# A change to a kernel

A Trainium2 kernel in raw Bass. Each change is traced through the code before it is run; then its result is given, and at the end why.

## The inputs

From the reference program:

~~~python
D_MODEL = 1024
BATCH = 1
SEQ = 256
DEPTH = 1
CHUNK = 64
Q_BLOCK = 128
EPS = 1e-6
MLA_HEADS = 8
QK_NOPE = 64
QK_ROPE = 32
QK_HEAD = QK_NOPE + QK_ROPE
V_HEAD = 64
Q_LORA = 256
KV_LORA = 128
ROPE_THETA = 10000.0
LRU_WIDTH = 1024
LRU_BLOCKS = 8
LRU_BW = LRU_WIDTH // LRU_BLOCKS
CONV_WIDTH = 4
LRU_C = 8.0
PEER_HEADS = 8
N_KEYS = 128
N_EXPERTS = N_KEYS * N_KEYS
PEER_DKEY = 256
PEER_HALF = PEER_DKEY // 2
PEER_TOPK = 16
TOKEN_BLOCK = 128
IN_COLS = Q_LORA + KV_LORA + QK_ROPE + 2 * LRU_WIDTH + 2 * D_MODEL
IN_SPLITS = [Q_LORA, Q_LORA + KV_LORA, Q_LORA + KV_LORA + QK_ROPE,
             Q_LORA + KV_LORA + QK_ROPE + LRU_WIDTH,
             Q_LORA + KV_LORA + QK_ROPE + 2 * LRU_WIDTH]
N_HEADS_ATTN = 8
HEAD_DIM = 64
ATTN_WIDTH = N_HEADS_ATTN * HEAD_DIM
MOBA_BLOCK = 256
MOBA_TOPK = 3
Q_CHUNK = 32
ROPE_THETA_2 = 500000.0
ROT_DIM = HEAD_DIM // 4
CONV_WIDTH_2 = 512
CONV_K = 3
N_BRANCH = 2
N_GROUPS = 4
EXPERTS_PER_GROUP = 8
TOPK_IN_GROUP = 2
N_MOD = 6
def setup_inputs(seed=0):
    out = dict(first_inputs(seed))
    for name, value in second_inputs(seed + 1).items():
        if name != "x":
            out[name + "_2"] = value
    return out
def setup_inputs(seed=0):
    import zlib
    import numpy as np
    out = dict(_drawn_inputs(seed))
    spreads = {}
    factors = {'norm1_g': 6.223,
     'q_a_norm_g': 8.0,
     'kv_a_norm_g': 8.0,
     'q_norm_g': 8.0,
     'k_norm_g': 8.0,
     'conv_b': 4.096,
     'b_rg': 8.0,
     'b_ig': 7.972,
     'norm2_g': 15.865,
     'g_norm1_2': 5.715,
     'g_norm2_2': 28.944,
     'g_q_2': 64.0,
     'g_k_2': 64.0,
     'conv_b_2': 64.0,
     'b_rg_2': 64.0,
     'b_re_2': 64.0}
    for name, (base, spread) in spreads.items():
        noise = np.random.default_rng([zlib.crc32(name.encode()), seed]).standard_normal(out[name].shape)
        drawn = base * np.exp(spread * noise) if base else spread * noise
        out[name] = __import__('jax').numpy.asarray(drawn.astype(out[name].dtype))
    for name, factor in factors.items():
        out[name] = (out[name] * factor).astype(out[name].dtype)
    return out
~~~

## The kernel

This version passes the check below. Parts that the changes do not touch are left out, as marked.

~~~python
import math
from contextlib import ExitStack
import numpy as np
import concourse.bass as bass
from concourse import mybir
from concourse.alu_op_type import AluOpType as ALU
F32 = mybir.dt.float32
I32 = mybir.dt.int32
U32 = mybir.dt.uint32
ACT = mybir.ActivationFunctionType
AX = mybir.AxisListType
P = 128
T = 256
TT = T // P
D = 1024
DC = D // P
EPS = 1e-6
# ... lines 18 to 52 left out
def slabs_layout():
    def wide(*names):
        return [(name, SLAB) for name in names]
    out = wide("ada0", "ada1", "ada2", "ada3") + [("in_small", 8 * (QC + KVC + KRC))] + wide("in_lx0", "in_lx1")
# ... lines 57 to 63 left out
def slab_of(a, name):
    def block(w, n0, n1):
        return w[:, n0:n1].reshape(-1, P, n1 - n0).transpose(1, 0, 2).reshape(P, -1)
    A0 = QC + KVC + KRC
    if name == "in_small":
# ... lines 69 to 88 left out
def constants():
# ... lines 90 to 92 left out
    parts.append(("ident", (p == j)))
    parts.append(("ones", np.ones((P, P))))
# ... lines 95 to 115 left out
        at += a.shape[1]
    return where, np.ascontiguousarray(np.concatenate([np.asarray(a, np.float32) for _, a in parts], 1))
def attention_plan(tag, fill):
    out = [(f"{tag}qT{i}", "A" if i % 2 else "D", []) for i in range(8)]
    out.append((f"{tag}S0", "D", []))
    for h in range(HEADS):
        if h + 1 < HEADS:
            out.append((f"{tag}S{h + 1}", "D", []))
        if h < HEADS - 1:
            out += fill.get(h, [])
        if h == 4:
            out.append((f"{tag}O0", "D", []))
        out.append((f"{tag}PT{h}", "A", []))
        if h == 5:
            out.append((f"{tag}AT0", "A", []))
    out += fill.get(HEADS - 1, [])
    out += [(f"{tag}O1", "D", [])] + fill.get(HEADS, []) + [(f"{tag}AT1", "A", [])] + fill.get(HEADS + 1, [])
    return out
def first_fill():
    fill = {h: [(f"mg{4 + h}", "A", [f"in_mg{2 + h // 2}"] if h % 2 else [])] for h in range(4)}
    for i, h in enumerate((4, 5, 6, 7)):
        fill[h] = [(f"yl{i}", "D", [f"o_lru{i // 2}"] if i % 2 else [])]
    return fill
def second_fill():
    fill = {h: [(f"zc{h}", "D", ["in2_5"] if h else [])] for h in range(2)}
    for i in range(8):
# ... lines 142 to 148 stand in the diff
    pl += [(f"lr{i}", "A", ["gates"] if i == 7 else []) for i in range(8)]
    pl += [(f"lg{i}", "A", [f"in_lg{i // 2}"] if i % 2 else []) for i in range(4)]
    pl += [(f"mg{i}", "A", [f"in_mg{i // 2}"] if i % 2 else []) for i in range(4)]
# ... lines 152 to 163 stand in the diff
    pl += [(f"zx{i}", "A", ["in2_3"] if i else []) for i in range(2)]
    pl += [(f"zb{i}", "A", ["in2_4"] if i else []) for i in range(2)]
    pl += attention_plan("b", second_fill())
# ... lines 167 to 173 stand in the diff
def bank_plan(plan):
    banks, turn = [], 0
    tail = {"rt0": 4, "rt1": 5, "hu0": 0, "hu1": 1, "hu2": 2, "hu3": 3, "pos": 7, "cnt": 6}
    for name, _, _ in plan:
        if name in tail:
            banks.append(tail[name])
        elif name[:2] in ("ht", "acc"[:2]) and name[-1] in "0123" and name[:-1] in ("ht", "acc"):
            banks.append(int(name[-1]))
        elif name[:2] in ("pq", "sc") and name[2:].isdigit():
            banks.append(4 + turn % 4)
            turn += 1
        else:
            banks.append(len(banks) % 8)
    before, last = [], {}
    for n, b in enumerate(banks):
        before.append(last.get(b))
        last[b] = n
    return banks, before
def build(nc, g, out):
    ctx = ExitStack()
    with ctx:
        program(nc, g, out, ctx)
def program(nc, g, out, ctx):
    COL, NCOL = columns_layout()
    ROW, NROWV = rows_layout()
    CST = constants()[0]
# ... lines 200 to 202 left out
    def sem(name):
        return ctx.enter_context(nc.semaphore(name))
    slabs = sb("weight_slabs", [P, NSLOT, SLAB])
    rows = sb("gathered_rows", [P, 4, 2 * D])
    xT = sb("xT", [P, DC, T])
    hT = sb("hT", [P, DC, T])
# ... lines 209 to 212 left out
    amul = sb("amul", [P, 4, DC])
    crow = sb("silu_c_rows", [P, D])
    var = sb("var", [P, 512])
    std = sb("std", [P, 512])
    rst = sb("rstd", [P, 512])
    newt = sb("newton", [P, 512])
# ... lines 219 to 222 left out
    zero = sb("zero", [P, P])[:, :]
# ... lines 224 to 240 left out
    ident, ones = K("ident"), K("ones")
# ... lines 242 to 255 left out
    NORMS = {n: i + 1 for i, n in enumerate(("n1", "lora", "aqk", "n2", "n3", "bqk", "n4"))}
# ... lines 257 to 270 left out
    MOE_SLOT = [cycle[(len(late) + q) % NSLOT] for q in range(6)]
    SL += [("moe2_w1", SLAB)] + [(f"moe{e}_{w}", SLAB) for e in range(2) for w in ("w1", "w3", "w2")] + [("moe2_w3", SLAB)]
    A0 = QC + KVC + KRC
    for q in range(6):
        slot_of[f"moe{q // 3}_{('w1', 'w3', 'w2')[q % 3]}"] = MOE_SLOT[q]
    slot_of["moe2_w1"], slot_of["moe2_w3"] = NSLOT, NSLOT + 1
    SLAB_AT = {name: n for n, (name, _) in enumerate(SL)}
    SLOT = [slot_of[name] for name, _ in SL]
    slab_before, last_in = [], {}
    for n, (name, _) in enumerate(SL):
        slab_before.append(last_in.get(SLOT[n]))
        last_in[SLOT[n]] = name
    slab_done = {s: n for n, (_, _, done) in enumerate(PLAN) for s in done}
    loads_of_slot, slab_value = [0] * (NSLOT + 2), []
    for n in range(len(SL)):
        loads_of_slot[SLOT[n]] += 16
        slab_value.append(loads_of_slot[SLOT[n]])
    m0, m1, m2, m3, m4, m5 = MOE_SLOT
    BLOCK_SLOTS = [(m0, m1, m2), (m3, m4, m5), (NSLOT, NSLOT + 1, m0), (m1, m2, m3), (m4, m5, m0), (m1, m2, m3)]
    block_value = [[slab_value[SLAB_AT[f"moe{b}_{w}"]] if b < 2 or (b == 2 and w != "w2") else loads_of_slot[BLOCK_SLOTS[b][q]] + 16
                    for q, w in enumerate(("w1", "w3", "w2"))] for b in range(4)]
    pair_base = [max(block_value[b][q] for b in range(4) for q in range(3) if BLOCK_SLOTS[b][q] == m) for m in range(NSLOT)]
    DOTTED = [f"ada{i}" for i in range(12)] + [f"bda{i}" for i in range(12)]
    slab_loaded = [sem(f"slab{i}_loaded") for i in range(NSLOT + 2)]
    x_in, consts_in, extras_in = sem("x_in"), sem("consts_in"), sem("extras_in")
    c_in, dots_done = sem("c_row_in"), sem("slab_dots_done")
# ... lines 297 to 303 stand in the diff
    lora_sq, lora_ready = sem("lora_squares"), sem("lora_ready")
    lam_exp = sem("lambda_exp")
    lru_const = sem("lru_constants")
    conv_ready = sem("conv_ready")
    gate_val = sem("gate_value")
    decay_ready, decay_sq = sem("decay_ready"), sem("one_minus_a2")
    input_scale = sem("input_scale")
    lru_root = sem("lru_root")
    rec_ready = sem("rec_ready")
    qk_in, qk_square, qk_ready = sem("qk_in"), sem("qk_square"), sem("qk_ready")
    bias_ready, exp_ready = sem("max_ready"), sem("exp_ready")
    y_ready, x_ready, x_part = sem("y_ready"), sem("x_ready"), sem("x_part_ready")
    stored = sem("stored")
    best_ready, best_exp = sem("best_ready"), sem("best_exp")
    gate_ready, dot_ready, act_value = sem("gate_ready"), sem("dot_ready"), sem("expert_act_value")
    index_ready = sem("expert_index_ready")
    row_in = [sem(f"row{k}_gathered") for k in range(NROW)]
    row_free = [sem(f"row{k}_free") for k in range(NROW)]
    route_step = sem("route_step")
    diag_ready = sem("diag_ready")
    routed_ready, route_exp = sem("routed_ready"), sem("route_exp")
    assign_ready, table_ready = sem("assignment_ready"), sem("block_table_ready")
    m_w13, m_x4, m_fold, m_xt = sem("moe_w13_done"), sem("moe_picked"), sem("moe_hidden_folded"), sem("moe_x_folded")
    m_pwt, m_w2, m_comb = sem("moe_place_turned"), sem("moe_w2_done"), sem("moe_combined")
    pick_ready, x4_out, xt_out = sem("moe_pick_ready"), sem("moe_x4_out"), sem("moe_xt_out")
    hp_out, silu_out, hid_ready = sem("moe_hp_out"), sem("moe_silu_out"), sem("moe_hidden_ready")
# ... lines 330 to 337 left out
    cq = rows_flat[:, 6400:6912].rearrange("p (c t) -> p c t", c=2)
# ... lines 339 to 348 left out
    rot = [newt[:, 256:512]] + [rows_flat[:, 5632 + 256 * i:5888 + 256 * i] for i in range(3)]
# ... lines 350 to 360 left out
    sqx = view(4120, 2048, "p (c t) -> p c t", c=DC)
# ... lines 362 to 424 left out
    outT = hT[:, :, :]
# ... lines 426 to 428 left out
    def _(sp):
        sp.dma_start(crow[:, :], g["c_row"].partition_broadcast(P)).then_inc(c_in, 16)
        for n, (name, words) in enumerate(SL):
# ... lines 432 to 435 left out
            if name == "ada1":
                sp.dma_start(xT[:, :, :], g["xT"]).then_inc(x_in, 16)
# ... lines 438 to 495 left out
    def _(pe):
        def begin(name):
            n = INDEX[name]
            if BEFORE[n] is not None:
                wait_emptied(pe, PLAN[BEFORE[n]][0])
            return ps[BANK[n]]
        def slab(name):
            n = SLAB_AT[name]
            pe.wait_ge(slab_loaded[SLOT[n]], slab_value[n])
            return slabs[:, SLOT[n], :]
        def done(ins):
            ins.then_inc(chunk_ready, 1)
        def feature_pair(name, w, f0, rhs, nk, fresh=None):
            b = begin(name)
            for t in range(2):
                for k in range(nk):
                    if fresh is not None and t == 0:
                        pe.wait_ge(h_ready, DC * fresh + k + 1)
                    last = nc.tensor.matmul(b[:, t * T:(t + 1) * T], w[:, k, f0 + t * P:f0 + (t + 1) * P],
                                            rhs(k) if callable(rhs) else rhs[:, k, :], start=(k == 0), stop=(k == nk - 1))
            done(last)
        def turn4(name, src, ready=None):
            b = begin(name)
            if ready:
                pe.wait_ge(*ready)
            for q in range(4):
                last = nc.tensor.transpose(b[:, q * P:(q + 1) * P], src(q), ident)
# ... lines 523 to 532 stand in the diff
                t, grp = divmod(i, 4)
                b = begin(f"{tag}qT{i}")
                pe.wait_ge(qk_ready, 2 * nth + 2)
                qk = qk1 if hd == HD1 else qk2
                for j in range(4):
                    last = nc.tensor.transpose(b[0:hd, j * P:(j + 1) * P], qk[:, t, grp * 4 + j, :], ident)
                done(last)
            def scores(h):
                b = begin(f"{tag}S{h}")
                q, k = qkT[0:hd, h, :], qkT[0:hd, HEADS + h, :]
                nc.tensor.matmul(b[:, 0:P], q[:, 0:P], k[:, 0:P], start=True, stop=True)
                done(nc.tensor.matmul(b[:, P:P + T], q[:, P:T], k, start=True, stop=True))
            wait_emptied(pe, f"{tag}qT6")
            wait_emptied(pe, f"{tag}qT7")
            def weighted(grp):
                b = begin(f"{tag}O{grp}")
                wait_emptied(pe, f"{tag}PT{4 * grp + 3}")
                for j in range(4):
                    hh = 4 * grp + j
                    pt = ptb[:, hh % 4, :]
                    vh = [vv[:, t, hh * HV:(hh + 1) * HV] for t in range(TT)]
                    nc.tensor.matmul(b[:, j * HV:(j + 1) * HV], pt[:, 0:P], vh[0], start=True, stop=True)
                    o1 = b[:, T + j * HV:T + (j + 1) * HV]
                    nc.tensor.matmul(o1, pt[:, P:2 * P], vh[0], start=True, stop=False)
                    last = nc.tensor.matmul(o1, pt[:, 2 * P:3 * P], vh[1], start=False, stop=True)
                done(last)
            def turn_heads(grp):
                wait_emptied(pe, f"{tag}O{grp}")
                turn4(f"{tag}AT{grp}", lambda q: att[:, q % 2, (2 * grp + q // 2) * P:(2 * grp + q // 2 + 1) * P])
            scores(0)
            for h in range(HEADS):
                if h + 1 < HEADS:
                    scores(h + 1)
                if h < HEADS - 1:
                    fill(h)
                if h == 4:
                    weighted(0)
                b = begin(f"{tag}PT{h}")
                pe.wait_ge(exp_ready, 2 * (HEADS * nth + h + 1))
                for q in range(3):
                    last = nc.tensor.transpose(b[:, q * P:(q + 1) * P], pb[:, h % 2, q * P:(q + 1) * P], ident)
                done(last)
                if h == 5:
                    turn_heads(0)
            fill(HEADS - 1)
            weighted(1)
            fill(HEADS)
            turn_heads(1)
            fill(HEADS + 1)
            wait_emptied(pe, f"{tag}AT1")
        pe.wait_ge(consts_in, 32)
        sum_squares("ss1", 0)
        w = slab3(8, A0)(slab("in_small"))
        feature_pair("cq", w, 0, hT, DC, fresh=0)
        b = begin("ckr")
        for k in range(DC):
            nc.tensor.matmul(b[:, 0:T], w[:, k, QC:QC + KVC], hT[:, k, :], start=(k == 0), stop=(k == DC - 1))
        for t in range(TT):
            for k in range(DC):
                last = nc.tensor.matmul(b[:, T + t * KRC:T + (t + 1) * KRC], hT[:, k, t * P:(t + 1) * P],
                                        w[:, k, QC + KVC:A0], start=(k == 0), stop=(k == DC - 1))
        done(last)
        feature_pair("lx0", slab3(8, 512)(slab("in_lx0")), 0, hT, DC)
        b = begin("sscq")
        pe.wait_ge(lora_sq, 1)
        nc.tensor.matmul(b[:, 0:T], ones, lsq[:, 0, :], start=True, stop=False)
        nc.tensor.matmul(b[:, 0:T], ones, lsq[:, 1, :], start=False, stop=True)
        done(nc.tensor.matmul(b[:, T:2 * T], ones, lsq[:, 2, :], start=True, stop=True))
        for i in range(1, 4):
            feature_pair(f"lx{i}", slab3(8, 512)(slab(f"in_lx{i // 2}")), T * (i % 2), hT, DC)
        pe.wait_ge(lora_ready, 1)
        s = slab("qkv")
        wq = slab3(2, 768)(s)
        for t in range(TT):
            for i in range(2):
                b = begin(f"qp{t}{i}")
                for k in range(2):
                    last = nc.tensor.matmul(b[:, 0:384], cq[:, k, t * P:(t + 1) * P], wq[:, k, i * 384:(i + 1) * 384],
                                            start=(k == 0), stop=(k == 1))
                done(last)
        for t in range(TT):
            for i in range(2):
                b = begin(f"kv{t}{i}")
                done(nc.tensor.matmul(b[:, :], ckv[:, t * P:(t + 1) * P], s[:, 1536 + i * 512:2048 + i * 512],
                                      start=True, stop=True))
        s = slab("gates")
        for c in range(DC):
            b = begin(f"lr{c}")
# ... lines 621 to 624 left out
            done(last)
        for i in range(4):
            feature_pair(f"lg{i}", slab3(8, 512)(slab(f"in_lg{i // 2}")), T * (i % 2), hT, DC)
        for i in range(4):
            feature_pair(f"mg{i}", slab3(8, 512)(slab(f"in_mg{i // 2}")), T * (i % 2), hT, DC)
        def beside(h):
            if h < 4:
                feature_pair(f"mg{4 + h}", slab3(8, 512)(slab(f"in_mg{2 + h // 2}")), T * (h % 2), hT, DC)
# ... lines 633 to 642 left out
        sum_squares("ss2", 1)
        def query(h, a=0, z=2 * DC):
            w = slab3(8, 512)(slab(f"w_query{h // 2}"))
            b = begin(f"pq{h}") if a == 0 else bank(f"pq{h}")
            for q in range(a, z):
# ... lines 648 to 651 left out
                last = nc.tensor.matmul(b[:, p * T:(p + 1) * T], w[:, k, f0:f0 + P], hT[:, k, :], start=(k == 0), stop=(k == DC - 1))
            if z == 2 * DC:
                done(last)
        def key_scores(h):
            keys = slab3(16, P)(slab("keys"))
            wait_emptied(pe, f"pq{h}")
            b = begin(f"sc{h}")
# ... lines 659 to 663 left out
            done(last)
        query(0)
        def turn_tokens(i):
            t, half = divmod(i, 2)
            turn4(f"ht{i}", lambda q: hT[:, 4 * half + q, t * P:(t + 1) * P])
# ... lines 669 to 675 left out
        pe.wait_ge(zero_ready, 1)
        for i in range(4):
            wait_emptied(pe, f"ht{i}")
            nc.tensor.matmul(ps[i][:, :], zero, cst[:, 0:512], start=True, stop=False)
# ... lines 680 to 698 left out
        for i in range(4):
            done(nc.tensor.matmul(ps[i][:, :], zero, cst[:, 0:512], start=False, stop=True))
        sum_squares("ss3", 2)
        def token_tile(name, slab_name, t, fresh=None):
            w = slab3(8, 512)(slab(slab_name))
            b = begin(name)
            for k in range(DC):
                if fresh is not None:
                    pe.wait_ge(h_ready, DC * fresh + k + 1)
                last = nc.tensor.matmul(b[:, :], hT[:, k, t * P:(t + 1) * P], w[:, k, :], start=(k == 0), stop=(k == DC - 1))
            done(last)
# ... lines 710 to 712 left out
        for n, kind in enumerate(("zx", "zb")):
            for i in range(2):
                feature_pair(f"{kind}{i}", slab3(8, 512)(slab(f"in2_{3 + n}")), T * i, hT, DC)
        def beside(h):
            if h < 2:
                feature_pair(f"zc{h}", slab3(8, 512)(slab("in2_5")), T * h, hT, DC)
            else:
                feature_pair(f"zg{h - 2}", slab3(8, 512)(slab(f"in2_{6 + (h - 2) // 2}")), T * (h % 2), hT, DC)
# ... lines 721 to 731 left out
        sum_squares("ss4", 3)
        rt = [begin(f"rt{t}") for t in range(TT)]
        for k in range(DC):
            pe.wait_ge(h_ready, 24 + k + 1)
            for t in range(TT):
                last = nc.tensor.matmul(rt[t][:, 0:NROUTE], hT[:, k, t * P:(t + 1) * P], wroute[:, k, :], start=(k == 0), stop=(k == DC - 1))
                if k == DC - 1:
                    done(last)
        for i in range(4):
            t, half = divmod(i, 2)
            turn4(f"hu{i}", lambda q, t=t, half=half: hT[:, 4 * half + q, t * P:(t + 1) * P])
        for c in range(4):
            wait_emptied(pe, f"hu{c}")
            nc.tensor.matmul(ps[c][:, :], zero, cst[:, 0:512], start=True, stop=False)
        pe.wait_ge(assign_ready, 1)
        b = begin("pos")
        before = K("before")
        nc.tensor.matmul(b[:, 0:32], before, assign[:, 0, :], start=True, stop=True)
        nc.tensor.matmul(b[:, 32:64], before, assign[:, 1, :], start=True, stop=False)
        done(nc.tensor.matmul(b[:, 32:64], ones, assign[:, 0, :], start=False, stop=True))
        b = begin("cnt")
        nc.tensor.matmul(b[:, 0:32], ones, assign[:, 0, :], start=True, stop=False)
        done(nc.tensor.matmul(b[:, 0:32], ones, assign[:, 1, :], start=False, stop=True))
# ... lines 755 to 778 left out
        def expert_block(n1, par, slots, values, first=False):
# ... lines 780 to 782 left out
            pe.wait_ge(xt_out, n1)
            pe.wait_ge(y0_out, n1)
# ... lines 785 to 792 left out
            pe.wait_ge(pick_ready, n1 + 1)
            pe.wait_ge(y1_out, n1)
            pick_tokens(1 - par)
            if not first:
                pe.wait_ge(placeT_out, n1)
                combine(1 - par)
            pe.wait_ge(hp_out, n1)
            pe.wait_ge(hid_ready, n1)
# ... lines 801 to 803 left out
            pe.wait_ge(place_ready, n1)
            for t in range(TT):
                last = nc.tensor.transpose(Db[:, t * P:(t + 1) * P], place[:, t, :], ident)
            last.then_inc(m_pwt, 1)
            pe.wait_ge(x4_out, n1 + 1)
            fold_x()
            pe.wait_ge(hid_ready, n1 + 1)
# ... lines 811 to 829 left out
        for c in range(4):
            last = nc.tensor.matmul(ps[c][:, :], zero, cst[:, 0:512], start=False, stop=True)
        last.then_inc(m_comb, 1)
    @block.scalar
    def _(act):
        A = nc.scalar.activation
        def take(name):
            act.wait_ge(chunk_ready, INDEX[name] + 1)
            return bank(name)
        def freed(ins):
            ins.then_inc(emptied["A"], 1)
# ... lines 841 to 845 left out
        def root(n, width):
            act.wait_ge(var_ready, n)
            A(std[:, 0:width], var[:, 0:width], ACT.Sqrt).then_inc(std_ready, 1)
        def modulated(n):
            shift = mod[:, n // 2, 24 * (n % 2):24 * (n % 2) + DC]
            for c in range(DC):
                act.wait_ge(scaled_ready, DC * n + c + 1)
                A(hT[:, c, :], hT[:, c, :], ACT.Identity, bias=shift[:, c:c + 1]).then_inc(h_ready, 1)
        def squares(n):
            for i in range(4):
                act.wait_ge(x_part, 4 * (n - 1) + i + 1)
                A(sqx[:, 2 * i:2 * i + 2, :], xT[:, 2 * i:2 * i + 2, :], ACT.Square).then_inc(square_ready, 1)
        def qk_squares(tag, hd, nth):
# ... lines 859 to 863 left out
            root(NORMS[f"{tag}qk"], 32)
        def attention_rest(tag, hd, nth, fill):
            scale = hd ** -0.5
            for i in range(1, 8, 2):
                t, grp = divmod(i, 4)
                b = take(f"{tag}qT{i}")
                freed(A(qkT[0:hd, grp * 4:grp * 4 + 4, t * P:(t + 1) * P],
                        b[0:hd, :].rearrange("p (h t) -> p h t", h=4), ACT.Copy))
            def soft_head(h):
                act.wait_ge(bias_ready, HEADS * nth + h + 1)
                for t, (a, z) in enumerate(((0, P), (P, 3 * P))):
                    A(pb[:, h % 2, a:z], sm[:, h % 2, a:z], ACT.Exp, bias=nmax[:, h, t:t + 1], scale=scale,
                      accum_out=rsum[:, t, h:h + 1]).then_inc(exp_ready, 1)
            def heads_turned(grp):
                b = take(f"{tag}AT{grp}")
                freed(A(attT[:, 2 * grp:2 * grp + 2, :], b[:, :].rearrange("p (c t) -> p c t", c=2), ACT.Copy))
            soft_head(0)
            for h in range(HEADS):
                if h + 1 < HEADS:
                    soft_head(h + 1)
                if h < HEADS - 1:
                    fill(h)
                freed(A(ptb[:, h % 4, :], take(f"{tag}PT{h}")[:, 0:3 * P], ACT.Copy))
                if h == 5:
                    heads_turned(0)
            fill(HEADS - 1)
            fill(HEADS)
            heads_turned(1)
            fill(HEADS + 1)
        act.wait_ge(c_in, 16)
# ... lines 894 to 900 stand in the diff
        A(trig[:, 5, :], trig[:, 3, :], ACT.Sin).then_inc(trig_done, 1)
        act.wait_ge(lru_const, 1)
        A(small[:, 2, :], small[:, 1, :], ACT.Exp).then_inc(lam_exp, 1)
        root(NORMS["lora"], 512)
        for t in range(TT):
            for i in range(2):
                b = take(f"qp{t}{i}")
                freed(A(qk1[:, t, 4 * i:4 * i + 4, :], b[:, 0:384].rearrange("p (h d) -> p h d", h=4), ACT.Copy))
        act.wait_ge(lru_const, 2)
        for c in range(DC):
            act.wait_ge(conv_ready, DC)
            b = take(f"lr{c}")
            A(dec[:, c, :], b[:, 0:T], ACT.Exp, bias=small[:, 8, c:c + 1], scale=-1.0)
            freed(A(lxm[:, c, :], b[:, T:2 * T], ACT.Tanh, bias=small[:, 9, c:c + 1], scale=0.5))
        qk_squares("a", HD1, 0)
        for c in range(DC):
            act.wait_ge(gate_val, c + 1)
            act.wait_ge(input_scale, c + 1)
            A(lxm[:, c, :], dec[:, c, :], ACT.Tanh, scale=small[:, 6, c:c + 1]).then_inc(decay_ready, 1)
            A(dec[:, c, :], dec[:, c, :], ACT.Exp, scale=small[:, 7, c:c + 1]).then_inc(decay_ready, 1)
        for i in range(4):
            freed(A(gate[:, 2 * i:2 * i + 2, :], take(f"lg{i}")[:, :].rearrange("p (c t) -> p c t", c=2), ACT.Gelu_apprx_tanh))
        act.wait_ge(decay_sq, DC)
        A(lxm[:, :, :], lxm[:, :, :], ACT.Sqrt, scale=0.25).then_inc(lru_root, 1)
        def merge_gate(i):
            freed(A(merge[:, 2 * i:2 * i + 2, :], take(f"mg{i}")[:, :].rearrange("p (c t) -> p c t", c=2), ACT.Tanh, scale=0.5))
        for i in range(4):
            merge_gate(i)
        act.wait_ge(rec_ready, 1)
        attention_rest("a", HD1, 0, lambda h: merge_gate(4 + h) if h < 4 else None)
# ... lines 931 to 937 stand in the diff
                act.wait_ge(chunk_ready, INDEX[f"sc{h - 2}"] + 1)
            freed(A(qT[:, h % 2, :], take(f"pq{h}")[:, :], ACT.Copy))
        def scores_out(h):
            freed(A(sc[:, h, :], take(f"sc{h}")[:, :], ACT.Copy))
        def soft(m):
            act.wait_ge(best_ready, m + 1)
            A(gsoft[:, m, :], gsoft[:, m, :], ACT.Exp, accum_out=gsum[:, m, 0:1]).then_inc(best_exp, 1)
        query_out(0)
        for i in range(2):
            freed(A(htok[:, i // 2, (i % 2) * 512:(i % 2 + 1) * 512], take(f"ht{i}")[:, :], ACT.Copy))
        scores_out(0)
        for i in (2, 3):
            freed(A(htok[:, i // 2, (i % 2) * 512:(i % 2 + 1) * 512], take(f"ht{i}")[:, :], ACT.Copy))
        query_out(1)
        scores_out(1)
        soft(0)
        soft(1)
        for m in range(NPAIR):
            act.wait_ge(gate_ready, m + 1)
            for r in range(TOPK):
                n = m * TOPK + r
                k, col = r % NROW, n % 32
                j, h = n % (2 * TOPK), m // 2 + 2
                if h < PH and j == 2 * DC + 2:
                    query_out(h)
                if h < PH and j == 2 * DC + 6:
                    scores_out(h)
                act.wait_ge(dot_ready, n + 1)
                link(A(gact[:, col:col + 1], dots[:, col:col + 1], ACT.Gelu_apprx_tanh))
                link(A(wexp[:, col:col + 1], gact[:, col:col + 1], ACT.Copy, scale=gsoft[:, m, r:r + 1]))
                if n >= NROW:
                    act.wait_ge(row_free[k], n // NROW)
                A(diag[:, k, :], ident, ACT.Copy, scale=wexp[:, col:col + 1]).then_inc(diag_ready, 1)
# ... lines 971 to 977 stand in the diff
        for t in range(TT):
            freed(A(vv[:, t, :], take(f"zv{t}")[:, :], ACT.Copy))
        qk_squares("b", HD2, 1)
        for dst, kind in ((zx, "zx"), (zb, "zb")):
            for i in range(2):
                freed(A(dst[:, 2 * i:2 * i + 2, :], take(f"{kind}{i}")[:, :].rearrange("p (c t) -> p c t", c=2), ACT.Copy))
        def branch_gate(h):
            if h >= 2:
                i = h - 2
# ... lines 987 to 993 stand in the diff
        act.wait_ge(routed_ready, 1)
        A(gexp4[:, :, :], logit[:, :, 0:4], ACT.Exp).then_inc(route_exp, 1)
        act.wait_ge(routed_ready, 2)
        A(gate2v[:, :, 1:2], gate2v[:, :, 0:1], ACT.Exp).then_inc(route_exp, 1)
        act.wait_ge(m_xt, 1)
        A(xts[:, 0, :, :, :], ps[7][:, T:2 * T].rearrange("p (c a s) -> p c a s", c=4, a=2), ACT.Copy).then_inc(xt_out, 1)
        def expert_block(n1, par):
            act.wait_ge(m_w13, n1)
            A(hps[:, :], ps[4][:, :], ACT.Copy).then_inc(hp_out, 1)
            act.wait_ge(m_fold, n1)
            act.wait_ge(hid_ready, n1)
            A(sil[:, :, :], ps[6][:, 0:T].rearrange("p (c a s) -> p c a s", c=4, a=2)[:, :, 0, :], ACT.Silu)\
                .then_inc(silu_out, 1)
            act.wait_ge(m_xt, n1 + 1)
            A(xts[:, 1 - par, :, :, :], ps[7][:, T:2 * T].rearrange("p (c a s) -> p c a s", c=4, a=2), ACT.Copy)\
                .then_inc(xt_out, 1)
            A(placeT[:, par, :], ps[7][:, 0:T], ACT.Copy).then_inc(placeT_out, 1)
            act.wait_ge(m_w2, n1 * 2 - 1)
            A(y4s[:, par, 0:512], ps[4][:, :], ACT.Copy).then_inc(y0_out, 1)
        for b in range(4):
            expert_block(b + 1, b % 2)
        act.wait_ge(table_ready, 1)
        npair = act.value_load(npair_sb[0:1, :], min_val=NEXP // 2, max_val=(NEXP + OVER) // 2)
        with act.Fori(2, npair) as i:
            for par in range(2):
# ... lines 1019 to 1030 left out
                nc.gpsimd.indirect_dma_start(
                    out=row_at[k], out_offset=None, in_=g["expert_uv"],
                    in_offset=bass.IndirectOffsetOnAxis(ap=eidx[:, m, r:r + 1], axis=0)).then_inc(row_in[k], 16)
    @block.vector
    def _(dve):
        V = nc.vector
        steps = [0]
        def link(ins):
            steps[0] += 1
            ins.then_inc(dve_step, 1)
            dve.wait_ge(dve_step, steps[0])
        def take(name):
            dve.wait_ge(chunk_ready, INDEX[name] + 1)
            return bank(name)
        def freed(name, ins):
            ins.then_inc(emptied["D"], 1)
            dve.wait_ge(emptied["D"], evacs("D", INDEX[name]))
        def pair(b, n=2):
            return b[:, :].rearrange("p (c t) -> p c t", c=n)
        def inverse_root(n, width):
            v, s, r, w = var[:, 0:width], std[:, 0:width], rst[:, 0:width], newt[:, 0:width]
            dve.wait_ge(std_ready, n)
            link(V.reciprocal(r, s))
            link(V.tensor_tensor(w, r, r, ALU.mult))
            link(V.tensor_tensor(w, w, v, ALU.mult))
            link(V.tensor_scalar(w, w, -0.5, 1.5, ALU.mult, ALU.add))
# ... lines 1057 to 1069 stand in the diff
            link(V.scalar_tensor_tensor(out=amul[:, n, :], in0=mod[:, b, 24 * k + 8:24 * k + 16], scalar=1.0, in1=C(gname),
                                        op0=ALU.add, op1=ALU.mult))
        def slab_dots(name):
            n = SLAB_AT[name]
            b, at = (0, 4 * int(name[3:])) if name[0] == "a" else (1, 4 * int(name[3:]))
            dve.wait_ge(silu_ready, 1 + b)
            dve.wait_ge(slab_loaded[SLOT[n]], slab_value[n])
            for q in range(4):
                w = slabs[:, SLOT[n], q * D:(q + 1) * D]
                ins = V.tensor_tensor_reduce(out=w, in0=w, in1=crow[:, :], scale=1.0, scalar=0.0, op0=ALU.mult, op1=ALU.add,
                                             accum_out=mod[:, b, at + q:at + q + 1])
            ins.then_inc(dots_done, 1)
            dve.wait_ge(dots_done, DOTTED.index(name) + 1)
        def mod_bias(b, r):
            a0 = COL["b_ada_2" if b else "b_ada"][0] + 16 * r
            link(V.tensor_tensor(mod[:, b, 16 * r:16 * r + 16], mod[:, b, 16 * r:16 * r + 16], cols[:, a0:a0 + 16], ALU.add))
            if r == 1:
                link(V.tensor_scalar(mod[:, b, 16:24], mod[:, b, 16:24], 0.5, None, ALU.mult))
        def qk_var(tag, hd, nth):
            sq = sq1 if hd == HD1 else sq2
            dve.wait_ge(qk_square, 2 * nth + 2)
            for t in range(TT):
                ins = V.tensor_reduce(out=var[:, 16 * t:16 * t + 16], in_=sq[:, t, :, :], axis=AX.X, op=ALU.add)
            link(ins)
            V.tensor_scalar(var[:, 0:32], var[:, 0:32], 1.0 / hd, EPS, ALU.mult, ALU.add).then_inc(var_ready, 1)
            dve.wait_ge(var_ready, NORMS[f"{tag}qk"])
        def qk_norm(tag, hd, nth, t, r0, half, cos, sin, gq, gk):
            qk = (qk1 if hd == HD1 else qk2)[:, t, :, :]
            link(V.tensor_tensor(qk, qk, rst[:, 16 * t:16 * t + 16].unsqueeze(2).to_broadcast([P, 16, hd]), ALU.mult))
# ... lines 1099 to 1110 left out
            V.nop().then_inc(qk_ready, 1)
        def attention(tag, hd, nth, bound, fill):
            scale = hd ** -0.5
            for i in range(0, 8, 2):
                t, grp = divmod(i, 4)
                b = take(f"{tag}qT{i}")
                freed(f"{tag}qT{i}", V.tensor_copy(qkT[0:hd, grp * 4:grp * 4 + 4, t * P:(t + 1) * P],
                                                   b[0:hd, :].rearrange("p (h t) -> p h t", h=4)))
            def head_in(h):
# ... lines 1120 to 1123 left out
                freed(f"{tag}S{h}", V.tensor_tensor(s, take(f"{tag}S{h}")[:, 0:3 * P], bound, ALU.min))
# ... lines 1125 to 1135 left out
        def heads_out(tag, nth, grp):
            dve.wait_ge(exp_ready, 2 * (HEADS * nth + 4 * grp + 4))
            link(V.reciprocal(rinv[:, :, 4 * grp:4 * grp + 4], rsum[:, :, 4 * grp:4 * grp + 4]))
            b = take(f"{tag}O{grp}")
            freed(f"{tag}O{grp}", V.tensor_tensor(
# ... lines 1141 to 1143 left out
        def merge_first(name, i, gates):
            freed(name, V.scalar_tensor_tensor(out=yT[i], in0=gates, scalar=1.0, in1=pair(take(name)), op0=ALU.add, op1=ALU.mult))
        def merge_second(name, i, gates):
            tmp = ytmp[:, i % 2, :].rearrange("p (c t) -> p c t", c=2)
            freed(name, V.scalar_tensor_tensor(out=tmp, in0=gates, scalar=1.0, in1=pair(take(name)), op0=ALU.add, op1=ALU.mult))
            link(V.tensor_tensor(yT[i], yT[i], tmp, ALU.add))
        def residual(name, b, i):
            bk = take(f"{name}{i}")
            for q in range(2):
                c = 2 * i + q
                ins = V.scalar_tensor_tensor(out=xT[:, c, :], in0=bk[:, q * T:(q + 1) * T], scalar=mod[:, b, 16 + c:17 + c],
                                             in1=xT[:, c, :], op0=ALU.mult, op1=ALU.add)
            freed(f"{name}{i}", ins)
            V.nop().then_inc(x_part, 1)
        V.memset(zero, 0.0).then_inc(zero_ready, 1)
# ... lines 1159 to 1162 left out
        stream_norm(0, "ss1", "n1")
# ... lines 1164 to 1195 left out
        V.nop().then_inc(trig_arg, 1)
# ... lines 1197 to 1205 left out
        link(V.scalar_tensor_tensor(out=q, in0=q, scalar=1.0, in1=z, op0=ALU.add, op1=ALU.mult))
        link(V.tensor_scalar(small[:, 10, :], small[:, 10, :], 0.0, None, ALU.max))
        link(V.scalar_tensor_tensor(out=q, in0=q, scalar=2.0, in1=small[:, 10, :], op0=ALU.mult, op1=ALU.add))
        link(V.tensor_scalar(small[:, 6, :], q, 8.0, None, ALU.mult))
        link(V.tensor_scalar(small[:, 7, :], q, -8.0, None, ALU.mult))
        V.nop().then_inc(lru_const, 1)
        freed("cq", V.tensor_copy(cq[:, :, :], pair(take("cq"))))
        b = take("ckr")
        V.tensor_copy(ckv, b[:, 0:T])
        freed("ckr", V.tensor_copy(krope[:, :, :], b[:, T:T + 64].rearrange("p (t r) -> p t r", t=TT)))
        link(V.tensor_tensor(lsq[:, 0:2, :], cq[:, :, :], cq[:, :, :], ALU.mult))
        V.tensor_tensor(lsq[:, 2, :], ckv, ckv, ALU.mult).then_inc(lora_sq, 1)
        def lru_in(i):
            freed(f"lx{i}", V.tensor_copy(lx[:, 2 * i:2 * i + 2, 3:3 + T], pair(take(f"lx{i}"))))
        lru_in(0)
        def conv(c):
            dst = xc[:, c, :]
            link(V.tensor_scalar(dst, lx[:, c, 0:T], C("conv_w", c), C("conv_b", c), ALU.mult, ALU.add))
            for j in range(1, 4):
                ins = V.scalar_tensor_tensor(out=dst, in0=lx[:, c, j:j + T], scalar=C("conv_w", 8 * j + c), in1=dst,
# ... lines 1226 to 1229 left out
        b = take("sscq")
        V.tensor_scalar(var[:, 0:T], b[:, 0:T], 1.0 / QC, EPS, ALU.mult, ALU.add)
        freed("sscq", V.tensor_scalar(var[:, T:2 * T], b[:, T:2 * T], 1.0 / KVC, EPS, ALU.mult, ALU.add))
        V.nop().then_inc(var_ready, 1)
        conv(0)
        conv(1)
        inverse_root(NORMS["lora"], 512)
        for k in range(2):
            V.scalar_tensor_tensor(out=cq[:, k, :], in0=cq[:, k, :], scalar=C("q_a_norm_g", k), in1=rst[:, 0:T],
                                   op0=ALU.mult, op1=ALU.mult)
        V.scalar_tensor_tensor(out=ckv, in0=ckv, scalar=C("kv_a_norm_g", 0), in1=rst[:, T:2 * T],
# ... lines 1241 to 1245 left out
        for t in range(TT):
            for i in range(2):
                b = take(f"kv{t}{i}")[:, :].rearrange("p (h d) -> p h d", h=4)
                V.tensor_copy(qk1[:, t, 8 + 4 * i:12 + 4 * i, 0:HV], b[:, :, 0:HV])
                freed(f"kv{t}{i}", V.tensor_copy(vv[:, t, T * i:T * (i + 1)].rearrange("p (h d) -> p h d", h=4), b[:, :, HV:2 * HV]))
# ... lines 1251 to 1263 left out
        inverse_root(NORMS["aqk"], 32)
# ... lines 1265 to 1292 left out
        V.nop().then_inc(y_ready, 1)
# ... lines 1294 to 1296 left out
        stream_norm(1, "ss2", "n2")
        scaled(1)
        def route(m, part):
            n = [0 if part == 0 else 7]
            def then(ins, plain=False):
# ... lines 1302 to 1304 left out
                if plain:
                    V.tensor_copy(carrier, zero[:, 0:1])
# ... lines 1307 to 1329 left out
        def second_half(m, then, top16):
# ... lines 1331 to 1335 left out
            for q in range(2):
                ins = V.tensor_tensor(hot[:, q, :, :], bhalff[:, q, :].unsqueeze(2).to_broadcast([P, TOPK, TOPK]),
                                      K("iota32")[:, 0:TOPK].unsqueeze(1).to_broadcast([P, TOPK, TOPK]), ALU.is_equal)
            then(ins)
            for q in range(2):
                ins = V.tensor_tensor(hot[:, q, :, :], hot[:, q, :, :], itopf[:, q, :].unsqueeze(1).to_broadcast([P, TOPK, TOPK]), ALU.mult)
# ... lines 1342 to 1375 left out
        for i in range(4):
            b = take(f"acc{i}")
            for q in range(2):
                c = 2 * i + q
                ins = V.scalar_tensor_tensor(out=xT[:, c, :], in0=b[:, q * T:(q + 1) * T], scalar=mod[:, 0, 40 + c:41 + c],
                                             in1=xT[:, c, :], op0=ALU.mult, op1=ALU.add)
            freed(f"acc{i}", ins)
            V.nop().then_inc(x_part, 1)
        stream_norm(2, "ss3", "n3")
# ... lines 1385 to 1388 left out
        for t in range(TT):
            freed(f"zk{t}", V.tensor_copy(qk2[:, t, 8:16, :], take(f"zk{t}")[:, :].rearrange("p (h d) -> p h d", h=8)))
            wait_emptied(dve, f"zq{t}")
            V.nop().then_inc(qk_in, 1)
        slab_dots("bda6")
        qk_var("b", HD2, 1)
        inverse_root(NORMS["bqk"], 32)
# ... lines 1396 to 1402 left out
        def beside(h):
            if h < 2:
                freed(f"zc{h}", V.tensor_tensor(cx[:, 2 * h:2 * h + 2, 2:2 + T], pair(take(f"zc{h}")), zx[:, 2 * h:2 * h + 2, :], ALU.mult))
# ... lines 1406 to 1424 left out
        V.nop().then_inc(y_ready, 1)
        for i in range(4):
            residual("xp", 1, i)
        stream_norm(3, "ss4", "n4")
# ... lines 1429 to 1432 left out
        for s in (y0_out, y1_out, placeT_out, hid_ready, m_pwt):
            V.nop().then_inc(s, 1)
        a0 = ROW["b_rg_2"][0]
        for t in range(TT):
            freed(f"rt{t}", V.tensor_tensor(logit[:, t, :], take(f"rt{t}")[:, 0:NROUTE], rowv[:, a0:a0 + NROUTE], ALU.add))
# ... lines 1438 to 1458 left out
        V.nop().then_inc(assign_ready, 1)
        V.tensor_tensor(gate2v[:, :, 0:1], top8[:, 1, :, 1:2], top8[:, 1, :, 0:1], ALU.subtract).then_inc(routed_ready, 1)
        freed("pos", V.scalar_tensor_tensor(out=kplus[:, :, :], in0=take("pos")[:, 0:64].rearrange("p (t n) -> p t n", t=TT), scalar=-KEY_OUT,
# ... lines 1462 to 1470 left out
        freed("cnt", V.tensor_copy(cntv, take("cnt")[:, 0:32]))
# ... lines 1472 to 1474 left out
        link(V.tensor_reduce(out=gate2v[:, :, 2:3], in_=gexp4[:, :, :], axis=AX.X, op=ALU.add))
        link(V.scalar_tensor_tensor(out=gate2v[:, :, 3:4], in0=gate2v[:, :, 1:2], scalar=1.0, in1=gate2v[:, :, 2:3], op0=ALU.add, op1=ALU.mult))
# ... lines 1477 to 1482 left out
        def overflow_experts():
# ... lines 1484 to 1486 left out
            link(V.tensor_tensor_scan(out=cum, data0=ones[:, 0:32], data1=extra, initial=0.0, op0=ALU.mult, op1=ALU.add))
# ... lines 1488 to 1509 left out
        def expert_block(n1, par, here, ahead):
            dve.wait_ge(m_pwt, n1)
# ... lines 1512 to 1514 left out
            dve.wait_ge(m_x4, n1 + 1)
            V.tensor_copy(x4s, ps[5][:, :]).then_inc(x4_out, 1)
            dve.wait_ge(silu_out, n1)
# ... lines 1518 to 1520 left out
            dve.wait_ge(m_w2, n1 * 2)
# ... lines 1522 to 1529 left out
        V.nop().then_inc(table_ready, 1)
# ... lines 1531 to 1536 left out
        for c in range(DC):
            ins = V.scalar_tensor_tensor(out=outT[:, c, :], in0=ps[c // 2][:, (c % 2) * T:(c % 2 + 1) * T], scalar=mod[:, 1, 40 + c:41 + c],
                                         in1=xT[:, c, :], op0=ALU.mult, op1=ALU.add)
        ins.then_inc(x_ready, 1)
def kernel(**inputs):
# ... lines 1542 to 1555 left out
    arrays = {
        "xT": a["x"][0].T.reshape(DC, P, T).transpose(1, 0, 2),
# ... lines 1558 to 1581 left out
~~~

## The check

Each version is built for the chip and then run in the instruction-level simulator with its race detector on. The run must end, and the outputs must be finite and agree with the reference within bounds. A version can fail by a data race, a semaphore race, a deadlock, NaN or inf, wrong values, a read of memory that it has not written, or a refusal by the build. The simulator fills memory that was never written with NaN and refuses most reads of bytes that still belong to an earlier tile.

## Change 1, to the kernel above

~~~diff
--- before.py
+++ after.py
@@ -142,7 +142,7 @@
         fill[2 + i] = [(f"zg{i}", "A", [f"in2_{6 + i // 2}"] if i % 2 else [])]
     return fill
 def make_plan():
-    pl = [("ss1", "D", []), ("cq", "D", []), ("ckr", "D", ["in_small"]), ("lx0", "D", []), ("sscq", "D", [])]
+    pl = [("ss1", "D", []), ("ss1r", "D", []), ("cq", "D", []), ("ckr", "D", ["in_small"]), ("lx0", "D", []), ("sscq", "D", [])]
     pl += [(f"lx{i}", "D", [f"in_lx{i // 2}"] if i % 2 else []) for i in range(1, 4)]
     pl += [(f"qp{t}{i}", "A", []) for t in range(2) for i in range(2)]
     pl += [(f"kv{t}{i}", "D", ["qkv"] if (t, i) == (1, 1) else []) for t in range(2) for i in range(2)]
@@ -152,12 +152,12 @@
     pl += attention_plan("a", first_fill())
     pl += [(f"ya{i}", "D", ["o_attn"] if i == 3 else []) for i in range(4)]
     pl += [(f"xo{i}", "D", [f"w_out{i // 2}"] if i % 2 else []) for i in range(4)]
-    pl += [("ss2", "D", [])]
+    pl += [("ss2", "D", []), ("ss2r", "D", [])]
     pl += [("pq0", "A", []), ("ht0", "A", []), ("ht1", "A", []), ("sc0", "A", []), ("ht2", "A", []), ("ht3", "A", [])]
     for h in range(1, PH):
         pl += [(f"pq{h}", "A", [f"w_query{h // 2}"] if h % 2 else []), (f"sc{h}", "A", ["keys"] if h == PH - 1 else [])]
     pl += [(f"acc{i}", "D", []) for i in range(4)]
-    pl += [("ss3", "D", [])]
+    pl += [("ss3", "D", []), ("ss3r", "D", [])]
     pl += [(f"zq{t}", "A", []) for t in range(2)]
     pl[-1] = (pl[-1][0], "A", ["in2_0"])
     pl += [("zk0", "D", []), ("zk1", "D", ["in2_1"]), ("zv0", "A", []), ("zv1", "A", ["in2_2"])]
@@ -167,7 +167,7 @@
     pl += [(f"wa{i}", "D", ["w_pa"] if i == 3 else []) for i in range(4)]
     pl += [(f"wb{i}", "D", ["w_pb"] if i == 3 else []) for i in range(4)]
     pl += [(f"xp{i}", "D", [f"w_o_2{i // 2}"] if i % 2 else []) for i in range(4)]
-    pl += [("ss4", "D", [])]
+    pl += [("ss4", "D", []), ("ss4r", "D", [])]
     pl += [("rt0", "D", []), ("rt1", "D", [])] + [(f"hu{i}", "A", []) for i in range(4)]
     pl += [("pos", "D", []), ("cnt", "D", [])]
     return pl
@@ -297,7 +297,7 @@
     dve_step = sem("dve_step")
     act_step = sem("act_step")
     zero_ready = sem("zero_ready")
-    silu_ready, square_ready = sem("silu_ready"), sem("square_ready")
+    silu_ready, square_ready, rstd_diag = sem("silu_ready"), sem("square_ready"), sem("rstd_diagonal_ready")
     var_ready, std_ready = sem("var_ready"), sem("std_ready")
     scaled_ready, h_ready = sem("scaled_ready"), sem("h_ready")
     trig_arg, trig_done = sem("trig_arg"), sem("trig_done")
@@ -523,10 +523,18 @@
             done(last)
         def sum_squares(name, n):
             b = begin(name)
+            nc.tensor.matmul(b[:, 0:TT], zero, ones[:, 0:TT], start=True, stop=False)
             for k in range(DC):
                 if k % 2 == 0:
                     pe.wait_ge(square_ready, 4 * n + k // 2 + 1)
-                last = nc.tensor.matmul(b[:, 0:T], ones, sqx[:, k, :], start=(k == 0), stop=(k == DC - 1))
+                for t in range(TT):
+                    last = nc.tensor.matmul(b[:, t:t + 1], sqx[:, k, t * P:(t + 1) * P], ones[:, 0:1], start=False,
+                                            stop=(k == DC - 1 and t == TT - 1))
+            done(last)
+            b = begin(f"{name}r")
+            pe.wait_ge(rstd_diag, n + 1)
+            for t in range(TT):
+                last = nc.tensor.matmul(b[:, t * P:(t + 1) * P], ones, newt[:, t * P:(t + 1) * P], start=True, stop=True)
             done(last)
         def attention(tag, hd, nth, fill):
             for i in range(8):
@@ -894,7 +902,7 @@
         A(crow[:, :], crow[:, :], ACT.Silu).then_inc(silu_ready, 1)
         act.wait_ge(x_in, 16)
         A(sqx[:, :, :], xT[:, :, :], ACT.Square).then_inc(square_ready, 4)
-        root(1, T)
+        root(NORMS["n1"], TT)
         modulated(0)
         act.wait_ge(trig_arg, 1)
         A(trig[:, 4, :], trig[:, 2, :], ACT.Sin).then_inc(trig_done, 1)
@@ -931,7 +939,7 @@
         act.wait_ge(c_in, 32)
         A(crow[:, :], crow[:, :], ACT.Silu).then_inc(silu_ready, 1)
         squares(1)
-        root(NORMS["n2"], T)
+        root(NORMS["n2"], TT)
         modulated(1)
         def query_out(h):
             if h >= 2:
@@ -971,7 +979,7 @@
             if m + 2 < NPAIR:
                 soft(m + 2)
         squares(2)
-        root(NORMS["n3"], T)
+        root(NORMS["n3"], TT)
         modulated(2)
         for t in range(TT):
             freed(A(qk2[:, t, 0:8, :], take(f"zq{t}")[:, :].rearrange("p (h d) -> p h d", h=8), ACT.Copy))
@@ -987,7 +995,7 @@
                 freed(A(merge[:, 2 * i:2 * i + 2, :], take(f"zg{i}")[:, :].rearrange("p (c t) -> p c t", c=2), ACT.Tanh, scale=0.5))
         attention_rest("b", HD2, 1, branch_gate)
         squares(3)
-        root(NORMS["n4"], T)
+        root(NORMS["n4"], TT)
         modulated(3)
         for i in range(4):
             freed(A(htok[:, i // 2, (i % 2) * 512:(i % 2 + 1) * 512], take(f"hu{i}")[:, :], ACT.Copy))
@@ -1057,13 +1065,18 @@
             link(V.tensor_tensor(r, r, w, ALU.mult))
         def stream_norm(n, name, norm):
             b = take(name)
-            freed(name, V.tensor_scalar(var[:, 0:T], b[:, 0:T], 1.0 / D, EPS, ALU.mult, ALU.add))
+            freed(name, V.tensor_scalar(var[:, 0:TT], b[:, 0:TT], 1.0 / D, EPS, ALU.mult, ALU.add))
             V.nop().then_inc(var_ready, 1)
-            inverse_root(NORMS[norm], T)
+            inverse_root(NORMS[norm], TT)
+            for t in range(TT):
+                ins = V.tensor_scalar(newt[:, t * P:(t + 1) * P], ident, rst[:, t:t + 1], None, ALU.mult)
+            ins.then_inc(rstd_diag, 1)
         def scaled(n):
+            b = take(f"ss{n + 1}r")
             for c in range(DC):
-                V.scalar_tensor_tensor(out=hT[:, c, :], in0=xT[:, c, :], scalar=amul[:, n, c:c + 1], in1=rst[:, 0:T],
+                V.scalar_tensor_tensor(out=hT[:, c, :], in0=xT[:, c, :], scalar=amul[:, n, c:c + 1], in1=b[:, 0:T],
                                        op0=ALU.mult, op1=ALU.mult).then_inc(scaled_ready, 1)
+            freed(f"ss{n + 1}r", V.nop())
             dve.wait_ge(h_ready, DC * (n + 1))
         def amuls(n, gname):
             b, k = divmod(n, 2)
~~~

### Trace

1. Hunks in diff order.
- Plan: `ss1r`, `ss2r`, `ss3r`, `ss4r` are added as "D" chunks after `ss1`..`ss4`. INDEX, evacuation counts and the rotating bank numbers shift.
- Semaphores: `rstd_diag` is new.
- PE `sum_squares`: a `zero` matmul opens columns 0:2, sixteen N=1 matmuls add into them, then a second bank takes `ones` times `newt` blocks.
- ACT: four `root` calls narrow from 256 to 2 columns.
- DVE: `stream_norm` works on 2 columns and builds two 128x128 diagonals in `newt`. `scaled` reads rstd from the PSUM bank of `ss{n+1}r` and frees it with a nop.

2. Plan and banks. `ss1` is index 0, bank 0; `ss1r` is index 1, bank 1; `cq` moves to 2, `ckr` to 3, `lx0` to 4, `sscq` to 5. `bank_plan` derives `before` from the same list, so `begin` waits for whatever chunk last held the bank. Names in `tail`, `ht*`, `acc*` and `pq/sc` keep fixed rules, and their predecessors are recomputed too. PE order is ss, ssr, next, which matches the list. DVE evacuates `ss1` in `stream_norm`, then `ss1r` in `scaled(0)`, then `cq`; lines between the first two are partly left out, but the printed order agrees with the plan. Counts close.

3. Arithmetic of the first group. Stationary `sqx[:, k, t*P:(t+1)*P]` is [128 features, 128 tokens]; moving `ones[:, 0:1]` is [128,1]; the output is one sum per token on partition p, column t. Over k=0..7, columns 0 and 1 receive all 1024 features. Could interleaving two columns lose a partial sum? The Trainium skill's PSUM page says a `start` clears the written bits of the whole bank for the quadrants. Here only the zero matmul has start=True; its write to columns 0:2 sets those bits on all 128 partitions, and every later one is start=False, so each adds. With `zero` all zero and `ones` finite, the seed is 0. The values are right if `zero` holds zeros at that time.

4. Who writes `zero`, and does PE wait for it? The writer is DVE: `V.memset(zero, 0.0).then_inc(zero_ready, 1)`. `zero` is its own allocation, `sb("zero", [P, P])`, not part of the constants load. PE's printed body begins:
`pe.wait_ge(consts_in, 32)`
`sum_squares("ss1", 0)`
Inside, `begin("ss1")` has BEFORE None, so it waits for nothing. The next instruction is `nc.tensor.matmul(b[:, 0:TT], zero, ones[:, 0:TT], start=True, stop=False)`. The first `square_ready` wait comes after it, in the k loop. `pe.wait_ge(zero_ready, 1)` stands much later, before the `ps[i]` openings for the `acc` chunks.

5. Does some other path order the memset before that read? `consts_in` counts DMA loads; 32 is two completions of 16, and these are not increments made by DVE after the memset. Whether the issuing queue itself waits on DVE before the constants load is in lines left out, but the printed start of the SP queue opens with a `c_row` load and no wait. ACT's increments come after this matmul for PE. The old first PE matmul read only `ones` and `sqx`, covered by `consts_in` and `square_ready`, so `zero` had no early PE reader and needed no early wait. The new read therefore has no edge from the memset. In time the memset is likely to finish during the DMA latency, so the data would probably be zeros rather than NaN fill, yet nothing orders the two accesses. This is a RAW race on `zero`, [128,128] fp32, between DVE and PE. The later calls `ss2`, `ss3` and `ss4` come after DVE work that PE has waited on through `emptied`, so those reads are ordered.

6. Diagonal and broadcast. `inverse_root` with width 2 links each step, ending with `link(V.tensor_tensor(r, r, w, ALU.mult))`, so `rst[:, 0:2]` is complete before it is used as a pointer scalar. `w` is `newt[:, 0:2]`; its last read is inside that linked instruction, so overwriting `newt[:, 0:128]` is ordered. Two tensor_scalar writes fill 0:128 and 128:256. The increment is on the second; the Trainium skill describes VectorE's queue as strict FIFO, which carries the first write before the second completes. PE waits `rstd_diag` n+1, values 1, 2, 3, 4, one producer each. `ones.T @ diag` puts rstd of token j on every partition, column j: correct. Two start=True matmuls in one bank use disjoint columns and each is finished alone, so the second clearing bits harms nothing.

7. Reuse of `newt`. The next printed write is `inverse_root(NORMS["lora"], 512)`, after DVE's `take("ss1r")` inside `scaled(0)`, which waits for PE's second matmul. `rot[0]` begins at `newt[:, 256:512]`, outside the diagonals. Closed by that take.

8. `scaled` reading PSUM. in0 is SBUF, in1 is PSUM: one PSUM tensor input, legal. `freed(f"ss{n + 1}r", V.nop())` counts a sequencer instruction, which the PSUM page says is not a completion signal. Can PE reuse the bank while c=7 is still read? For n=0 the bank-1 successor is index 9, after `feature_pair("cq", ..., fresh=0)`, where PE waits `h_ready` up to 8; ACT gives the eighth only after `scaled_ready` 8, attached to the STT itself. PE is thus already behind the reads. For n=3, the router loop waits `h_ready` to 32. For n=2, `token_tile` carries a `fresh` path whose call is left out. For n=1 the wait inside `query` is left out. DVE's own `h_ready` wait follows. No printed line fails here.

9. Deadlock. For ss1: PE sums, DVE takes, ACT `root(NORMS["n1"], 2)` signals `std_ready`, DVE builds the diagonals, PE broadcasts, DVE scales, ACT emits h. PE's `rstd_diag` wait needs only the already signalled ss1 chunk, so there is no cycle. `var_ready` and `std_ready` counts are unchanged.

10. Weighing. The numbers and semaphore counts hold. The fault met first is PE's initial read of `zero` in `sum_squares("ss1", 0)`, unordered with DVE's memset because the `zero_ready` wait comes only later. It is present on every schedule as a missing edge and lies in PE's first instruction. The nop release is weaker and is closed where the lines are visible. The forecast is a race-detector failure on `zero`.

Verdict before the run: it fails with a data race (chance of passing: 6 in 100).

### Result

The version failed with a data race.

~~~text
RaceCondition: Single-core race (core 0)
READ(zero) without proper synchronization with prior op WRITE(zero) which is DVE instruction #1, but this READ is only synchronized with DVE instructions through #0.
Prior Instruction I-8030 : DVE Memset out=[dt.float32@zero_set:[[128, 128], [1, 128]]] mode=Const constant=0  update:S[zero_ready]++1
Current Instruction I-297 :  PE Matmult wait:S[consts_in]>=32 out=[dt.float32@bank0_set:[[512, 128], [1, 2]]] in=[dt.float32@constants_sb_set+128:[[1424, 128], [1, 2]], dt.float32@zero_set:[[128, 128], [1, 128]]] start_tensor_calc=True stop_tensor_calc=False tile_size=(128, 128) tile_position=(0, 0) 
~~~

## Trying a fix

Steps 4 and 5 already found it: PE's I-297, the `zero` matmul opening `sum_squares("ss1", 0)`, waits only for `consts_in` >= 32, while DVE's memset I-8030 signals `zero_ready`. PE has to wait for `zero_ready` before that first call; later calls are then covered too.

~~~diff
--- before.py
+++ after.py
@@ -590,4 +590,5 @@
             wait_emptied(pe, f"{tag}AT1")
         pe.wait_ge(consts_in, 32)
+        pe.wait_ge(zero_ready, 1)
         sum_squares("ss1", 0)
         w = slab3(8, A0)(slab("in_small"))
~~~

The memset itself raises `zero_ready` to 1 and depends on nothing from PE, so the new wait orders every PE read of `zero` without a cycle or a changed count. A hidden fault could remain: a left-out use of `newt` between `stream_norm` and `scaled`, or the two-column group whose last matmul, the one with `stop`, writes only column 1. The nop release looks closed, since `ss4r` falls in bank 6, away from `rt0` and `rt1`. Passing is likelier than not. Chance of passing: 77 in 100.

The patched version passed the check.

The run confirms that the wait orders the first read of `zero`, and the check accepts the rest of the change; the patched version was not run on a chip. The patch cures the fault and gives up no part of the change, only PE's freedom to start before the memset. The forecast's `newt` worry was a guess at left-out lines, and neither it nor the `stop` worry showed. The later `pe.wait_ge(zero_ready, 1)` is now redundant but harmless.

## Why change 1 failed

The deciding rule, which the Trainium skill's architecture page states, is that engines run in parallel and synchronize only through semaphores. Before the change, PE's first printed reader of `zero` was the opening of the `acc` banks, and it stood behind `pe.wait_ge(zero_ready, 1)`.

A chip lacks the edge too: a late memset would let stale bytes seed the two column sums. The DMA wait probably hides this in most runs, but does not guarantee it.

The trace in hindsight. Steps 4 and 5 decided it, and both hold. Step 5 left the SP queue's unseen waits open; the message settles that no DVE ordering came through them. Step 8 leaned on left-out waits for n=1 and n=2. Its recount holds for n=0: bank 1's next chunk, at index 9, is `qp00`. The patched version keeps the same `freed(f"ss{n + 1}r", V.nop())`, so the check accepts it, though that settles nothing about a chip.

To carry over. When a change makes an engine read a shared constant buffer earlier than before, find that buffer's writer and check that a wait standing before the new first read orders it after the write, either on the writer's own semaphore or through a chain of waits that leads back to the write. A wait for other constants that has no such chain, or a wait later in the queue, does not cover it.
